# A change to a kernel

A Trainium2 kernel in raw Bass. Each change is traced through the code before it is run; then its result is given, and at the end why.

## The inputs

From the reference program:

~~~python
D_MODEL = 1024
BATCH = 1
SEQ = 256
DEPTH = 2
CTX_LEN = 256
GRID_W = 64
HEAD_DIM = 64
N_Q_HEADS = 8
N_KV_HEADS = 2
GQA_GROUP = N_Q_HEADS // N_KV_HEADS
Q_WIDTH = N_Q_HEADS * HEAD_DIM
KV_WIDTH = N_KV_HEADS * HEAD_DIM
CONV_WIDTH = D_MODEL - Q_WIDTH
CONV_KERNEL = 31
IN_COLS = Q_WIDTH + 2 * KV_WIDTH + 2 * CONV_WIDTH
Q_BLOCK = 128
ROPE_THETA = 10000.0
ATTN_SCALE = HEAD_DIM ** -0.5
PEER_HEADS = 8
PEER_KEYS = 128
PEER_N = PEER_KEYS * PEER_KEYS
PEER_QDIM = 128
PEER_HALF = PEER_QDIM // 2
PEER_TOPK = 16
PEER_CHUNK = 128
EPS = 1e-6
DEPTH_2 = 1
D_MIX = D_MODEL
D_ATTN = D_MIX // 2
N_Q_HEADS_2 = D_ATTN // HEAD_DIM
Q_PER_KV = N_Q_HEADS_2 // N_KV_HEADS
WINDOW = 128
BLOCK = WINDOW
D_SSM = D_MIX - D_ATTN
SSM_GROUP = 16
N_SSM_GROUPS = D_SSM // SSM_GROUP
STATE = 64
D_KV = N_KV_HEADS * HEAD_DIM
D_IN = D_ATTN + 2 * D_KV + D_SSM
D_FF = ((8 * D_MODEL // 3 + 127) // 128) * 128
N_MOD = 9
_drawn_inputs = setup_inputs
def setup_inputs(seed=0):
    out = dict(first_inputs(seed))
    for name, value in second_inputs(seed + 1).items():
        if name != "x":
            out[name + "_2"] = value
    return out
def setup_inputs(seed=0):
    import zlib
    import numpy as np
    out = dict(_drawn_inputs(seed))
    spreads = {}
    factors = {'q_gain': 8.0,
     'k_gain': 8.0,
     'conv_b': 3.409,
     'ln_g': 4.512,
     'ln_b': 4.835,
     'beta_attn': 4.75,
     'beta_conv': 4.914,
     'final_g': 2.85,
     'g_pre_ff1_2': 5.216,
     'g_post_ff1_2': 7.48,
     'g_pre_mix_2': 3.383,
     'g_post_mix_2': 12.21,
     'attn_sinks_2': 16.012,
     'ssm_a_re_2': 64.0,
     'ssm_a_im_2': 36.12,
     'ssm_log_step_2': 44.72,
     'ssm_b_re_2': 51.664,
     'ssm_b_im_2': 58.36,
     'ssm_c_re_2': 57.12,
     'ssm_c_im_2': 53.408,
     'ssm_b_glu_2': 39.808,
     'g_attn_out_2': 23.726,
     'g_ssm_out_2': 26.055,
     'g_pre_ff2_2': 5.677,
     'g_post_ff2_2': 26.998}
    for name, (base, spread) in spreads.items():
        noise = np.random.default_rng([zlib.crc32(name.encode()), seed]).standard_normal(out[name].shape)
        drawn = base * np.exp(spread * noise) if base else spread * noise
        out[name] = __import__('jax').numpy.asarray(drawn.astype(out[name].dtype))
    for name, factor in factors.items():
        out[name] = (out[name] * factor).astype(out[name].dtype)
    return out
~~~

## The kernel

This version passes the check below. Parts that the changes do not touch are left out, as marked.

~~~python
from contextlib import ExitStack
import numpy as np
import concourse.bass as bass
from concourse import mybir
F32 = mybir.dt.float32
F32R = mybir.dt.float32r
U32 = mybir.dt.uint32
ALU = mybir.AluOpType
ACT = mybir.ActivationFunctionType
AX = mybir.AxisListType
M_, AD, SU = ALU.mult, ALU.add, ALU.subtract
RING = 4
# ... lines 13 to 37 left out
    CON["n"] = n
# ... lines 39 to 48 stand in the diff
    def __init__(self, name, sem, book, by=1):
        self.sem, self.by, self.n = sem, by, 0
        self.values = book.values.setdefault(name, {})
    def after(self, *labels):
        self.n += self.by
        self.note(*labels)
        return self.sem
    def note(self, *labels):
        for label in labels:
            self.values[label] = self.n
# ... lines 59 to 62 left out
        self.values, self.bank, self.slot, self.freed, self.buffer, self.low = {}, {}, {}, {}, {}, {}
        self.complete = False
class Waits:
    def __init__(self, engine):
        self.engine, self.met = engine, {}
    def wait_ge(self, signal, label):
        n = signal.at(label)
        if self.met.get(signal, 0) < n:
            self.met[signal] = n
# ... lines 72 to 77 stand in the diff
    def take(self, n):
        v = self.area[:, self.at:self.at + n]
        self.at += n
        assert self.at <= AREA, self.at
        return v
# ... lines 83 to 90 left out
    def __init__(self, tag, q, kT, vtok, groups, lay, bias=None, sinks=None):
# ... lines 92 to 101 left out
        g, _, _, qt = self.todo[n]
# ... lines 103 to 111 left out
class Memory:
    def __init__(self, nc, ctx, A, out, book):
        self.A, self.out, self.book = A, out, book
        def sb(name, n):
            return ctx.enter_context(nc.sbuf_tensor(name, [128, n], F32))
        self.XT = sb("xT", 4096).rearrange("p (k t) -> p k t", k=8)
        fr = ctx.enter_context(nc.sbuf_tensor("fr", [128, 16384], F32R))
# ... lines 119 to 126 stand in the diff
        mods = sb("mods", 2 * 96 + 72)
        self.MOD = [mods[:, 96 * l:96 * l + 96].rearrange("p (m s) -> p m s", s=2) for l in range(2)]
        self.ADA = mods[:, 192:264]
# ... lines 130 to 133 left out
        self.area = sb("area", AREA)
        self.PS = [ctx.enter_context(nc.psum_tensor(f"ps{i}", [128, 512], F32)) for i in range(8)]
        self.w_scratch = nc.dram_tensor("w_scratch", (16, 128, 32, 128), F32, kind="Internal").ap()
        self.g_scratch = nc.dram_tensor("g_scratch", (128, 128, 512), F32, kind="Internal").ap()
        def signal(name, by=1):
            return Signal(name, ctx.enter_context(nc.semaphore(name)), book, by)
        self.pe, self.act, self.dve, self.pool = (signal(f"{e}_done") for e in ("pe", "act", "dve", "pool"))
# ... lines 141 to 148 stand in the diff
        self.mixers = [self.mixer(l) for l in range(2)]
# ... lines 150 to 154 left out
    def v(self, name, j=None, w=1):
        o, n = VEC[name]
        return self.vec[:, o:o + n] if j is None else self.vec[:, o + j:o + j + w]
    def three(self, lhs, rhs, terms):
        return [(lhs(a, k), rhs(b, k)) for k in terms for a, b in ((0, 0), (0, 1), (1, 0))]
# ... lines 160 to 163 left out
    def slot(self, name, n):
        s = self.book.slot.get(name, 0)
        return self.ring[:, s * SLOT:s * SLOT + n]
    def here(self, name):
        return self.landed[self.book.slot.get(name, 0)], ("here", name)
    def tile(self, name, k=8):
        v = self.SR[self.book.buffer.get(name, 0)]
        return [v[:, s, :].rearrange("p (k m) -> p k m", k=k) for s in range(2)]
    def low(self, name):
        return self.pool if self.book.low.get(name) == "pool" else self.dve, ("low", name)
# ... lines 174 to 177 left out
        lay = Lay(self.area)
        b.last = l == 1
        b.Tq = 256 if b.last else 512
        b.streams = BOTH[:1] if b.last else BOTH
# ... lines 182 to 198 left out
        b.half = lambda h, k: (b.OT if h == 0 else b.y)[:, k, 0:b.Tq]
        return b
    def peer(self, l):
        class B:
            pass
        b = B()
        lay = Lay(self.area)
# ... lines 206 to 214 stand in the diff
        b.qT = lay.take(4096).rearrange("p (k t) -> p k t", k=8)
# ... lines 216 to 224 left out
        b.OH = lay.take(8 * 256).rearrange("p (h c q j) -> p h c q j", h=2, c=2, q=4)
# ... lines 226 to 252 stand in the diff
        self.F = lay.take(22 * 256).rearrange("p (m t) -> p m t", m=22)
        self.sg = [lay.take(256) for _ in range(2)]
        self.sqb = self.ACC[:, :, 256:512]
        lay = Lay(self.area)
# ... lines 257 to 274 left out
        XT, ACC = self.XT, self.ACC
# ... lines 276 to 285 left out
def sync_program(e, M):
    A, book, w = M.A, M.book, Waits(e)
    order = []
    def load(name, src, n):
        s = len(order) % RING
        if len(order) >= RING:
            for engine, label in book.freed.get(order[-RING], {}).items():
                w.wait_ge(M.done[engine], label)
        book.slot[name] = s
        order.append(name)
        dst = M.ring[:, s * SLOT:s * SLOT + n]
        if len(src.shape) == 3:
            dst = dst.rearrange("p (k m) -> p k m", k=src.shape[1])
        e.dma_start(dst, src).then_inc(M.landed[s].after(("here", name)), 16)
# ... lines 300 to 305 left out
    def mixer(l):
# ... lines 307 to 311 left out
        for c0 in W4:
            columns(("W", ("o", l), c0), A["w_o"][l], c0)
    def peer(l):
        b = M.peers[l]
# ... lines 316 to 328 stand in the diff
            columns(("W", ("up", n), 256 * c), A[f"w{n}_up"], 256 * c)
# ... lines 330 to 344 left out
    for mh in range(2):
# ... lines 346 to 349 left out
def tensor_program(e, M):
    pe, act, dve, pool, book = M.pe, M.act, M.dve, M.pool, M.book
    w = Waits(e)
    evacuated = [None] * 8
    kept = set()
    own = {}
    turn = [0]
    def bank(label, reader, among=None):
        if among is None:
            while turn[0] % 8 in kept:
                turn[0] += 1
            b = turn[0] % 8
            turn[0] += 1
        else:
            n = own.get(among, 0)
            own[among] = n + 1
            b = among[n % len(among)]
        if evacuated[b] is not None:
            w.wait_ge(*evacuated[b])
        evacuated[b] = reader
        book.bank[label] = b
        return M.PS[b]
    def products(o, pairs):
        for n, (lhs, rhs) in enumerate(pairs):
            ins = e.matmul(o, lhs, rhs, start=(n == 0), stop=(n == len(pairs) - 1))
        return ins
    def transposes(o, xs):
        for j, x in enumerate(xs):
            ins = e.transpose(o[:, 128 * j:128 * j + 128], x, M.c("ident"))
        return ins
# ... lines 380 to 401 left out
        for _ in range(n):
# ... lines 403 to 412 left out
    def squares(tag, n, T, src, lhs="ones"):
# ... lines 414 to 419 left out
    def project(tag, order, width, T, HR, ready, reader, then=lambda m: None):
# ... lines 421 to 516 left out
    def peer(l):
        b = M.peers[l]
        T, HR = b.T, b.HR
# ... lines 520 to 524 left out
        def u_product(a, steps):
            name = ("u", l, a)
            w.wait_ge(dve, ready)
            w.wait_ge(*M.low(name))
            o = bank(("pu", l, a), (act, ("gelu", l, a)))
            kept.add(book.bank[("pu", l, a)])
            v = M.tile(name)
            pairs = M.three(lambda s, k: v[s][:, k, :], lambda s, k: HR[:, s, k, 0:T], range(8))
            for n in range(steps):
                for m in range(24 * n // steps, 24 * (n + 1) // steps):
                    ins = e.matmul(o[:, 0:T], pairs[m][0], pairs[m][1], start=(m == 0), stop=(m == 23))
                if n == steps - 1:
                    ins.then_inc(pe.after(("pu", l, a), ("used", name)), 1)
# ... lines 538 to 546 stand in the diff
                next(filling, None)
# ... lines 548 to 550 left out
        for t in range(T // 128):
            for h4 in range(4):
                o = bank(("rt", l, t, h4), (dve, ("top", l, t, h4)))
                for j in range(4):
                    h, c = 4 * (h4 // 2) + j, h4 % 2
# ... lines 556 to 568 stand in the diff
                o = bank(("ow", l, quad), (act, ("stage", l, quad)))
                for j in range(4):
                    ins = e.matmul(o[:, 128 * j:128 * j + 128], b.OH[:, half, 0, j, :], b.OH[:, half, 1, j, :],
# ... lines 572 to 621 stand in the diff
        for wname, c, i in gate_up():
            m = 2 * c + i
            name = ("w", (wname, n), m)
            w.wait_ge(dve, ("low", "h", ("ff", n), 7))
            w.wait_ge(*M.low(name))
            o = bank((wname, n, m), (act, ("silu", n, m)) if wname == "gate" else (dve, ("F", n, m)))
            v = M.tile(name)
            products(o[:, 0:256], M.three(lambda s, k: v[s][:, k, :], lambda s, k: M.HR[1][:, s, k, 0:256],
                                          range(8))).then_inc(pe.after((wname, n, m), ("used", name)), 1)
        for m in range(8):
# ... lines 632 to 639 left out
            for kh in range(2):
# ... lines 641 to 645 left out
                ins.then_inc(pe.after(("down", n, m, kh)), 1)
# ... lines 647 to 655 left out
        yb = [4, 5]
# ... lines 657 to 682 left out
        for _ in scan:
# ... lines 684 to 686 left out
        for mh in range(2):
# ... lines 688 to 710 left out
def scalar_program(e, M):
    pe, act, dve, pool, book = M.pe, M.act, M.dve, M.pool, M.book
    w = Waits(e)
    A = M.A
    tiles = [0]
    holder = {}
    def ps(label):
        return M.PS[book.bank.get(label, 0)]
    def high(name, x, piece, n_buffers):
        s = tiles[0] % n_buffers
        tiles[0] += 1
        book.buffer[name] = s
        w.wait_ge(*M.here(piece))
        if s in holder:
            w.wait_ge(pe, ("used", holder[s]))
        holder[s] = name
        hi = M.SR[s][:, 0, :]
        if len(x.shape) == 3:
            hi = hi.rearrange("p (k m) -> p k m", k=x.shape[1])
        e.copy(hi, x).then_inc(act.after(("high", name)), 1)
    jobs = [0]
    def mods(n):
        for _ in range(n):
# ... lines 734 to 739 left out
                e.copy(M.mrow[:, 256 * (k % 2):256 * (k % 2) + 256], ps(("row", k))[:, 0:256]).then_inc(
                    act.after(("mrow", k)), 1)
# ... lines 742 to 746 left out
    def root(tag, rstd, n, T, free, eps=0):
# ... lines 748 to 771 left out
        before = None
# ... lines 773 to 779 left out
        def take(m):
            w.wait_ge(pe, ("pj", tag, m))
            e.copy(dst(m), ps(("pj", tag, m))[:, 0:T(m)]).then_inc(act.after(("pj", tag, m)), 1)
# ... lines 783 to 816 left out
    def mixer(l):
# ... lines 818 to 825 left out
        take = out_of(("in", l), lambda m: b.q[:, m, 0:Tq] if m < 4 else (b.kk if m == 4 else b.vT)[:, :], size)
# ... lines 827 to 846 left out
        def take_u(m):
            if m >= 10:
# ... lines 849 to 853 left out
                e.activation(b.tmps[m % 2][:, 0:Tq], ps(("pj", ("in", l), m))[:, 0:Tq], ACT.Sigmoid).then_inc(
# ... lines 855 to 860 left out
        for k in range(4):
            w.wait_ge(dve, ("lng", l, k))
            e.activation(b.y[:, k, 0:Tq], b.y[:, k, 0:Tq], ACT.Silu, bias=M.v(f"ln_b{l}", k)).then_inc(
# ... lines 864 to 867 left out
        before = None
        for m, c0, i in chunks(W4, 1024):
            weight(("o", l), 1024, m, c0, i, 2)
    def peer(l):
        b = M.peers[l]
        T, HR, nsr = b.T, b.HR, b.nsr
# ... lines 874 to 876 left out
        project(("pq", l), W4, 1024, out_of(("pq", l), lambda m: b.qT[:, m, 0:T], lambda m: T), nsr)
        w.wait_ge(*M.here(("keys", l)))
# ... lines 879 to 912 stand in the diff
                for qd in range(4):
                    w.wait_ge(pe, ("ow", l, quad))
                    if n_st >= 2:
                        w.wait_ge(M.w_stored[n_st % 2], ("w", l, n_st - 2))
                    w.wait_ge(dve, ("low", "h", ("peer", l), 7))
                    e.copy(sv[:, :, 4 * qd:4 * qd + 4],
# ... lines 919 to 964 stand in the diff
        w.wait_ge(dve, ("x16",))
        e.activation(g["rr"], g["x"], ACT.Exp).then_inc(act.after(("rr",)), 1)
        w.wait_ge(dve, ("fr",))
        e.activation(g["li"], g["fr"], ACT.Sin).then_inc(act.after(("li",)), 1)
        w.wait_ge(dve, ("y16",))
        e.activation(g["lr"], g["y"], ACT.Sin).then_inc(act.after(("lr",)), 1)
        for s in range(2):
            w.wait_ge(pe, ("bt", s))
            e.copy(M.BT[s], ps(("bt", s))[:, :].rearrange("p (k c m) -> p k c m", k=2, c=2)).then_inc(
                act.after(("bt", s)), 1)
    def feed_forward(n, ready):
        modulated(("ff", n), 256, M.frstd, M.HR[1], ready)
        before = None
        def take(wname, m):
            if wname == "gate":
                w.wait_ge(pe, ("gate", n, m))
                if m >= 2:
                    w.wait_ge(dve, ("F", n, m - 2))
                e.activation(M.sg[m % 2], ps(("gate", n, m))[:, 0:256], ACT.Silu).then_inc(act.after(("silu", n, m)), 1)
# ... lines 984 to 1042 left out
def vector_program(e, M):
    pe, act, dve, pool, book = M.pe, M.act, M.dve, M.pool, M.book
    w = Waits(e)
    def ps(label):
        return M.PS[book.bank.get(label, 0)]
    def tt(o, a, b, op, *labels):
        return e.tensor_tensor(o, a, b, op).then_inc(dve.after(*labels), 1)
# ... lines 1050 to 1053 left out
    def stt(o, a, s, b, op0, op1, *labels):
        return e.scalar_tensor_tensor(out=o, in0=a, scalar=s, in1=b, op0=op0, op1=op1).then_inc(dve.after(*labels), 1)
    def last():
        w.wait_ge(dve, dve.n)
    def low(name, x, piece):
        v = M.SR[book.buffer.get(name, 0)]
        hi, lo = v[:, 0, :], v[:, 1, :]
        if len(x.shape) == 3:
            hi, lo = (y.rearrange("p (k m) -> p k m", k=x.shape[1]) for y in (hi, lo))
        w.wait_ge(act, ("high", name))
        tt(lo, x, hi.bitcast(F32), SU, ("low", name))
        book.low[name] = "dve"
        book.freed.setdefault(piece, {})["dve"] = ("low", name)
# ... lines 1067 to 1069 left out
        for _ in range(n):
# ... lines 1071 to 1075 left out
        _, _, _, bias, dst, _ = M.job(k)
# ... lines 1077 to 1079 left out
    def add_one(x, *labels):
        ts(x, x, 1.0, None, AD, None, *labels)
# ... lines 1082 to 1085 left out
    def modulated(tag, streams, T, mult, add, rstd, HR, gain=None):
# ... lines 1087 to 1115 left out
    def project(tag, order, width, take=lambda m: None):
        before = None
# ... lines 1118 to 1215 left out
        for _ in tap:
# ... lines 1217 to 1233 left out
    def best16(sets):
        for S, W, top, at in sets:
            e.max(top[:, 0:8], S).then_inc(dve.after(), 1)
        n = dve.n
        for j, (S, W, top, at) in enumerate(sets):
            w.wait_ge(dve, n - len(sets) + 1 + j)
            e.match_replace(W, top[:, 0:8], S, -3.0e38).then_inc(dve.after(), 1)
        for S, W, top, at in sets:
            e.max_index(at[:, 0:8], top[:, 0:8], S).then_inc(dve.after(), 1)
        for j, (S, W, top, at) in enumerate(sets):
            w.wait_ge(dve, n + 1 + j)
            e.max(top[:, 8:16], W).then_inc(dve.after(), 1)
        n = dve.n
# ... lines 1247 to 1253 stand in the diff
        for h4 in range(4):
            o = ps(("rt", l, t, h4))
# ... lines 1256 to 1258 left out
            for j in range(4):
                hc = 2 * (4 * (h4 // 2) + j) + h4 % 2
# ... lines 1261 to 1267 stand in the diff
        bj = b.BJ.bitcast(U32).rearrange("p (h r) -> p h r", r=16)
        for h0 in (0, 4):
            cv = b.cand.rearrange("p (h a b) -> p h a b", h=4, a=16)
            last()
            tt(cv, tsv[:, h0:h0 + 4, 0, :].unsqueeze(3).to_broadcast([128, 4, 16, 16]),
# ... lines 1273 to 1279 stand in the diff
        e.tensor_copy(b.mxs, bs[:, :, 0]).then_inc(dve.after(), 1)
# ... lines 1281 to 1290 left out
        for c, (Rf, I) in enumerate(((b.R1f, b.I1), (b.R2f, b.I2))):
            for h0 in (0, 4):
# ... lines 1293 to 1297 left out
                last()
# ... lines 1299 to 1305 stand in the diff
        e.reciprocal(b.sm, b.sm).then_inc(dve.after(), 1)
        last()
        tt(ww, ww, b.sm.unsqueeze(2).to_broadcast([128, 8, 16]), M_, ("ww", l, t))
    def one_hot(l, quad):
        b = M.peers[l]
        half, tok = quad % 2, 4 * quad
        w.wait_ge(act, ("it", l, quad // 32))
        if quad >= 2:
            w.wait_ge(pe, ("ow", l, quad - 2))
# ... lines 1315 to 1319 left out
    def peer(l):
        b = M.peers[l]
        T, HR = b.T, b.HR
# ... lines 1323 to 1326 left out
        modulated(("peer", l), b.streams, T, lambda k, s: M.MOD[l][:, 32 + k, s:s + 1],
# ... lines 1328 to 1340 stand in the diff
        filling = early()
        def fill(n, own=True):
            mine[0] = own
            for _ in range(n):
                next(filling, None)
# ... lines 1346 to 1424 stand in the diff
# ... lines 1425 to 1520 left out
        before = None
        def take(wname, m):
            if wname == "up":
                w.wait_ge(pe, ("up", n, m))
                w.wait_ge(act, ("silu", n, m))
                tt(M.F[:, m, :], M.sg[m % 2], ps(("up", n, m))[:, 0:256], M_, ("F", n, m))
# ... lines 1527 to 1583 left out
        for _ in scan:
# ... lines 1585 to 1605 left out
# ... lines 1606 to 1621 stand in the diff
# ... lines 1622 to 1624 left out
def gpsimd_program(e, M):
    pe, act, dve, pool, book = M.pe, M.act, M.dve, M.pool, M.book
    w = Waits(e)
    A = M.A
    def mixer(l):
        if l == 1:
            w.wait_ge(dve, ("xp", 0, 7))
        e.memset(M.mixers[l].gp, 0.0).then_inc(pool.after(("gp", l)), 1)
    def peer(l):
# ... lines 1634 to 1656 stand in the diff
            for _ in range(n):
# ... lines 1658 to 1668 stand in the diff
                    for g8 in (14, 15):
                        w.wait_ge(M.w_read[g8 % 2], ("w", 0, g8))
# ... lines 1671 to 1719 stand in the diff
def build(nc, A, out, book):
    with ExitStack() as ctx:
        M = Memory(nc, ctx, A, out, book)
# ... lines 1723 to 1775 left out
    I = {k: np.asarray(v) for k, v in inputs.items()}
# ... lines 1777 to 1820 left out
    book = Book()
    for _ in range(2):
        nc = bacc.Bacc("TRN2", target_bir_lowering=False, num_devices=1)
        A = {k: nc.dram_tensor(f"in_{k}", v.shape, mybir.dt.from_np(v.dtype), kind="ExternalInput").ap()
             for k, v in arrays.items()}
# ... lines 1826 to 1829 left out
~~~

## The check

Each version is built for the chip and then run in the instruction-level simulator with its race detector on. The run must end, and the outputs must be finite and agree with the reference within bounds. A version can fail by a data race, a semaphore race, a deadlock, NaN or inf, wrong values, a read of memory that it has not written, or a refusal by the build. The simulator fills memory that was never written with NaN and refuses most reads of bytes that still belong to an earlier tile.

## Change 1, to the kernel above

~~~diff
--- before.py
+++ after.py
@@ -39,10 +39,8 @@
 _con_layout()
 JOBS = range(24)
 FIRST_JOBS = 8
-PARTS = (48, 72)
-PART_AT = [[76 + k for k in range(48)], [42 + k for k in range(72)]]
-EARLY = (74, 38)
-FILL_A, FILL_B, FILL_C, FILL_W = 5, 9, 7, 1
+PARTS = [("mod", m) for m in range(48)] + [("ada", m) for m in range(72)]
+FILLS = ((5, 9, 7, 1), (11, 20, 15, 2))
 LAG = 3
 LEAD, OUT_LAG = 2, 1
 class Signal:
@@ -72,6 +70,8 @@
             self.engine.wait_ge(signal.sem, n)
 def chunks(order, width):
     return [(c // 128 + i, c, i) for c in order for i in range(min(256, width - c) // 128)]
+def pool_skips(l, a):
+    return l == 1 and a % 2 == 1
 class Lay:
     def __init__(self, area, base=0):
         self.area, self.at = area, base
@@ -119,8 +119,7 @@
         self.HR = [fr[:, 0:8192].rearrange("p (s k t) -> p s k t", s=2, k=8),
                    fr[:, 0:4096].rearrange("p (s k t) -> p s k t", s=2, k=8)]
         self.SR = [fr[:, o:o + 2048].rearrange("p (s n) -> p s n", s=2) for o in (8192, 10240, 4096, 6144)]
-        self.AG = [fr[:, 12288 + 2048 * i:14336 + 2048 * i].rearrange("p (s a t) -> p s a t", s=2, a=2)
-                   for i in range(2)]
+        self.AG = [fr[:, 12288 + 1024 * i:13312 + 1024 * i].rearrange("p (s t) -> p s t", s=2) for i in range(4)]
         self.ACC = sb("acc", 4096).rearrange("p (k t) -> p k t", k=8)
         self.con = sb("con", CON["n"])
         self.vec = sb("vec", VEC["n"])
@@ -141,8 +140,8 @@
         self.done = {"pe": self.pe, "act": self.act, "dve": self.dve, "pool": self.pool}
         self.landed = [signal(f"slot{i}_landed", 16) for i in range(RING)]
         self.vec_in, self.con_in, self.x_in = (signal(f"{e}_in", 16) for e in ("vec", "con", "x"))
-        self.w_stored, self.w_read, self.g_stored, self.g_read = (
-            [signal(f"{e}{i}", 16) for i in range(2)] for e in ("w_stored", "w_read", "g_stored", "g_read"))
+        self.w_stored, self.w_read = ([signal(f"{e}{i}", 16) for i in range(2)] for e in ("w_stored", "w_read"))
+        self.g_stored, self.g_read = ([signal(f"{e}{i}", 16) for i in range(4)] for e in ("g_stored", "g_read"))
         self.out_stored = signal("out_stored", 16)
         self.rows_in = signal("rows_in", 16)
         self.part_in = [signal(f"part{i}_in", 16) for i in range(2)]
@@ -206,9 +205,9 @@
         b.T = 256 if l == 1 else 512
         b.HR = self.HR[l]
         b.nsr = 4 if l == 1 else 2
-        b.na = EARLY[l]
         b.streams = BOTH[:1] if l == 1 else BOTH
-        b.GS = [lay.take(512) for _ in range(2)]
+        b.ngs = 4 if l == 1 else 2
+        b.GS = [lay.take(b.T) for _ in range(b.ngs)]
         b.rstd = lay.take(512)
         base = lay.at
         b.iT = lay.take(3 * 512).rearrange("p (c t) -> p c t", c=3)
@@ -226,27 +225,19 @@
         b.stage = [self.ACC[:, 4 * i:4 * i + 4, :].rearrange("p k t -> p (k t)") for i in range(2)]
         b.keys = lay.take(1024).rearrange("p (h k) -> p h k", h=8)
         lay = Lay(self.area, base)
-        b.WG = [lay.take(4096) for _ in range(2)]
-        b.GL = [lay.take(1024).rearrange("p (a t) -> p a t", a=2) for _ in range(2)]
-        b.rows = [lay.take(1024) for _ in range(2 - l)]
-        b.part = [lay.take(1024) for _ in range(2)]
-        b.junk = self.area[:, 0:1024]
-        b.held = b.na // 2 - 1 if l == 0 else 0
-        b.units = []
-        for g in range(65):
-            if g < 64:
-                b.units += [("u", l, 2 * g), ("u", l, 2 * g + 1)]
-            if g >= 1:
-                b.units += [("v", l, g - 1, 0), ("v", l, g - 1, 1)]
-        b.work = [u for u in b.units if u[0] == "v" or u[2] >= b.na]
-        b.ahead = 1 if l == 0 else 2
+        b.WG = [lay.take(8 * b.T) for _ in range(2)]
+        b.GL = [lay.take(2 * b.T).rearrange("p (a t) -> p a t", a=2) for _ in range(4)]
+        flat = self.ACC.rearrange("p k t -> p (k t)")
+        b.Y = [b.WG[0][:, 1024 * i:1024 * i + 1024] for i in range(b.T // 128)]
+        if l == 0:
+            b.rows = [flat[:, 1024 * i:1024 * i + 1024] for i in range(3)]
+            b.part = [lay.take(1024) for _ in range(2)]
+            b.junk = self.area[:, 0:1024]
         return b
-    def u_tile(self, name):
-        _, l, a = name
+    def u_tile(self, l, a):
         return self.slot(("U", l, a // 2), 2048)[:, 1024 * (a % 2):1024 * (a % 2) + 1024]
-    def v_tile(self, name):
-        _, l, g, mh = name
-        return self.slot(("V", l, g), 2048).rearrange("p (a d) -> p a d", a=2)[:, :, 512 * mh:512 * mh + 512]
+    def v_tile(self, l, a):
+        return self.slot(("V", l, a // 2), 2048)[:, 1024 * (a % 2):1024 * (a % 2) + 1024]
     def second(self):
         lay = Lay(self.area)
         self.frstd = lay.take(256)
@@ -316,13 +307,10 @@
         for c0 in W4:
             columns(("W", ("pq", l), c0), A["peer_wq"][l], c0)
         load(("keys", l), A["keysT"][l], 1024)
-        for p in range(b.na // 2):
-            load(("U", l, p), A["peer_uT"][l, p], 2048)
-        for u in b.work:
-            if u[0] == "u" and u[2] % 2 == 0:
-                load(("U", l, u[2] // 2), A["peer_uT"][l, u[2] // 2], 2048)
-            if u[0] == "v" and u[3] == 0:
-                load(("V", l, u[2]), A["peer_v"][l].rearrange("(g a b) d -> g b a d", g=64, a=2)[u[2]], 2048)
+        for g in range(64):
+            load(("U", l, g), A["peer_uT"][l, g], 2048)
+        for g in range(64):
+            load(("V", l, g), A["peer_v"][l].rearrange("(g a b) d -> g b a d", g=64, a=2)[g], 2048)
     def feed_forward(n):
         for c in range(11):
             columns(("W", ("gate", n), 256 * c), A[f"w{n}_gate"], 256 * c)
@@ -538,9 +526,10 @@
                 yield
             kept.discard(book.bank[("pu", l, a)])
         def early():
-            for a in range(b.na):
+            for a in range(128):
                 yield from u_product(a, 4)
                 yield
+        fill_a, fill_b, fill_c, fill_w = FILLS[l]
         filling = early()
         def fill(n):
             for _ in range(n):
@@ -556,13 +545,13 @@
                     ins = e.matmul(o[:, 128 * j:128 * j + 128], b.qT[64 * c:64 * c + 64, h, 128 * t:128 * t + 128],
                                    b.keys[64 * c:64 * c + 64, h, :], start=True, stop=True)
                 ins.then_inc(pe.after(("rt", l, t, h4)), 1)
-                fill(FILL_A)
-            fill(2 * FILL_B)
-            fill(2 * FILL_C)
+                fill(fill_a)
+            fill(2 * fill_b)
+            fill(2 * fill_c)
             w.wait_ge(dve, ("ww", l, t))
             o = bank(("ti", l, t), (act, ("it", l, t)))
             transposes(o, (b.I1, b.I2, b.WW)).then_inc(pe.after(("ti", l, t)), 1)
-            fill(FILL_C)
+            fill(fill_c)
             for _ in range(32):
                 half = quad % 2
                 w.wait_ge(dve, ("oh", l, quad))
@@ -572,50 +561,34 @@
                                    start=True, stop=True)
                 ins.then_inc(pe.after(("ow", l, quad)), 1)
                 quad += 1
-                fill(FILL_W)
+                fill(fill_w)
         for _ in filling:
             pass
         pe.note(("chosen", l))
-        while turn[0] % 8:
-            turn[0] += 1
-        yb = []
-        if l == 1:
-            for m in range(4):
-                bank(("y", l, m), (dve, ("xp", l, 2 * m + 1)))
-                yb.append(book.bank[("y", l, m)])
-            kept.update(yb)
-        for u in b.units:
-            if u[0] == "u":
-                if u[2] >= b.na:
-                    for _ in u_product(u[2], 1):
-                        pass
-                continue
-            _, _, g, mh = u
-            v = M.tile(u, 2)
-            w.wait_ge(*M.low(u))
-            w.wait_ge(dve, ("alow", l, 2 * g + 1))
-            for mi in range(4):
-                m = 4 * mh + mi
-                pairs = M.three(lambda s, a: v[s][:, a, 128 * mi:128 * mi + 128],
-                                lambda s, a: M.AG[g % 2][:, s, a, 0:T], range(2))
-                labels = [("used", u), ("aused", l, g)] if mi == 3 else []
-                if l == 1:
-                    o = M.PS[yb[m // 2]][:, 256 * (m % 2):256 * (m % 2) + 256]
-                    for n, (x, y) in enumerate(pairs):
-                        ins = e.matmul(o, x, y, start=(g == 0 and n == 0 and m % 2 == 0),
-                                       stop=(g == 63 and n == 5 and m % 2 == 1), skip_group_check=True)
-                elif g < b.held:
-                    if g == 0:
-                        bank(("vacc", l, m), (dve if m % 2 == 0 else act, ("vacc", l, m)))
-                    for n, (x, y) in enumerate(pairs):
-                        ins = e.matmul(M.PS[m][:, 0:T], x, y, start=(g == 0 and n == 0),
-                                       stop=(g == b.held - 1 and n == 5), skip_group_check=True)
-                else:
-                    o = bank(("pvv", l, g, m), (dve, ("vadd", l, g, m)))
-                    ins = products(o[:, 0:T], pairs)
-                ins.then_inc(pe.after(("pvv", l, g, m), *labels), 1)
-        for x in yb:
-            kept.discard(x)
+        for tb in range(T // 128):
+            for half in range(2):
+                bank(("y", l, tb, half), (act if half == 0 else dve, ("yout", l, tb, half)), (2 * tb + half,))
+        for a in range(128):
+            name, x = ("v", l, a), M.AG[a % 4]
+            v = M.SR[book.buffer.get(name, 0)]
+            w.wait_ge(*M.low(name))
+            w.wait_ge(dve, ("alow", l, a))
+            for tb in range(T // 128):
+                for r, c in ((0, 0), (0, 1), (1, 0)):
+                    for half in range(2):
+                        ins = e.matmul(M.PS[2 * tb + half][:, :], x[:, r, 128 * tb:128 * tb + 128],
+                                       v[:, c, 512 * half:512 * half + 512], start=(a == 0 and (r, c) == (0, 0)),
+                                       stop=(a == 127 and (r, c) == (1, 0)), skip_group_check=True)
+                if a == 127:
+                    ins.then_inc(pe.after(("y", l, tb), ("used", name), ("vused", l, a)), 1)
+            if a < 127:
+                ins.then_inc(pe.after(("used", name), ("vused", l, a)), 1)
+        for m in range(8):
+            o = bank(("yt", l, m), (dve, ("xp", l, m)), (m,))
+            for tb in range(T // 128):
+                w.wait_ge(act if m < 4 else dve, ("yout", l, tb, m // 4))
+            transposes(o, [b.Y[tb][:, 128 * m:128 * m + 128] for tb in range(T // 128)]).then_inc(
+                pe.after(("yt", l, m)), 1)
         pe.note(("end", "peer", l))
     def feed_forward(n):
         squares(("ff", n), 8, 256, lambda k: M.ACC[:, k, 0:256])
@@ -879,34 +852,45 @@
         e.copy(b.keys, M.slot(("keys", l), 1024).rearrange("p (h k) -> p h k", h=8)).then_inc(act.after(("keys", l)), 1)
         book.freed.setdefault(("keys", l), {})["act"] = ("keys", l)
         def u_high(a):
-            high(("u", l, a), M.u_tile(("u", l, a)), ("U", l, a // 2), nsr)
+            high(("u", l, a), M.u_tile(l, a), ("U", l, a // 2), nsr)
+        def v_high(a):
+            high(("v", l, a), M.v_tile(l, a), ("V", l, a // 2), nsr)
+        def a_high(a):
+            w.wait_ge(dve, ("aw", l, a))
+            if a >= 4:
+                w.wait_ge(pe, ("vused", l, a - 4))
+            e.copy(M.AG[a % 4][:, 0, 0:T], b.GL[(a // 2) % 4][:, a % 2, :]).then_inc(act.after(("ahigh", l, a)), 1)
         def early():
             u_high(0)
-            for a in range(b.na):
-                if a + 1 < b.na:
+            for a in range(128):
+                if a + 1 < 128:
                     u_high(a + 1)
                 for _ in range(4):
                     yield
+                if a == 127:
+                    v_high(0)
+                    a_high(0)
                 w.wait_ge(pe, ("pu", l, a))
-                if a >= 2:
-                    w.wait_ge(M.g_stored[a % 2], ("g", l, a - 2))
-                e.activation(b.GS[a % 2][:, 0:T], ps(("pu", l, a))[:, 0:T], ACT.Gelu).then_inc(
+                if a >= b.ngs:
+                    w.wait_ge(M.g_stored[a % b.ngs], ("g", l, a - b.ngs))
+                e.activation(b.GS[a % b.ngs][:, 0:T], ps(("pu", l, a))[:, 0:T], ACT.Gelu).then_inc(
                     act.after(("gelu", l, a)), 1)
                 yield
+        fill_a, fill_b, fill_c, fill_w = FILLS[l]
         filling = early()
         def fill(n):
             for _ in range(n):
                 next(filling, None)
         quad = 0
         for t in range(T // 128):
-            fill(4 * FILL_A + 2 * FILL_B)
+            fill(4 * fill_a + 2 * fill_b)
             w.wait_ge(dve, ("wsub", l, t))
             e.activation(b.WW, b.WW, ACT.Exp).then_inc(act.after(("wexp", l, t)), 1)
-            fill(2 * FILL_C)
+            fill(2 * fill_c)
             w.wait_ge(pe, ("ti", l, t))
             e.copy(b.iT[:, :, 128 * t:128 * t + 128],
                    ps(("ti", l, t))[:, 0:384].rearrange("p (c t) -> p c t", c=3)).then_inc(act.after(("it", l, t)), 1)
-            fill(FILL_C)
+            fill(fill_c)
             for tb in range(8):
                 n_st = 8 * t + tb
                 sv = b.stage[n_st % 2].rearrange("p (a t) -> p a t", t=16)
@@ -919,46 +903,20 @@
                            ps(("ow", l, quad))[:, :].rearrange("p (t a) -> p a t", t=4)).then_inc(
                                act.after(("stage", l, quad)), 1)
                     quad += 1
-                    fill(FILL_W)
+                    fill(fill_w)
         for _ in filling:
             pass
-        def prepare(u):
-            if u[0] == "u":
-                u_high(u[2])
-            else:
-                high(u, M.v_tile(u), ("V", l, u[2]), nsr)
-        for u in b.work[:b.ahead]:
-            prepare(u)
-        n = 0
-        for u in b.units:
-            early_u = u[0] == "u" and u[2] < b.na
-            if not early_u:
-                if n + b.ahead < len(b.work):
-                    prepare(b.work[n + b.ahead])
-                n += 1
-            if u[0] == "u":
-                a = u[2]
-                g, j = a // 2, a % 2
-                x = b.GL[g % 2][:, j, 0:T]
-                if a == PART_AT[l][0] - 4:
-                    w.wait_ge(M.rows_in, ("rows", l))
-                    for i, y in enumerate(b.rows):
-                        e.activation(y, y, ACT.Silu).then_inc(act.after(("row", l, i)), 1)
-                if not early_u:
-                    w.wait_ge(pe, ("pu", l, a))
-                    if g >= 2:
-                        w.wait_ge(dve, ("alow", l, 2 * g - 3))
-                    e.activation(x, ps(("pu", l, a))[:, 0:T], ACT.Gelu).then_inc(act.after(("gelu", l, a)), 1)
-                w.wait_ge(dve, ("aw", l, a))
-                if g >= 2:
-                    w.wait_ge(pe, ("aused", l, g - 2))
-                e.copy(M.AG[g % 2][:, 0, j, 0:T], x).then_inc(act.after(("ahigh", l, a)), 1)
-            elif l == 0 and u[2] == b.held - 1:
-                for m in range(4 * u[3] + 1, 4 * u[3] + 4, 2):
-                    w.wait_ge(pe, ("pvv", l, u[2], m))
-                    for i in range(2):
-                        w.wait_ge(M.w_stored[i], ("w", l, T // 8 - 2 + i))
-                    e.copy(M.ACC[:, m, 0:T], M.PS[m][:, 0:T]).then_inc(act.after(("vacc", l, m)), 1)
+        for a in range(1, 128):
+            if l == 0 and a == 8:
+                w.wait_ge(M.rows_in, ("rows",))
+                for y in b.rows:
+                    e.activation(y, y, ACT.Silu).then_inc(act.after(("rows",)), 1)
+            v_high(a)
+            a_high(a)
+        w.wait_ge(dve, ("aw", l, 119))
+        for tb in range(T // 128):
+            w.wait_ge(pe, ("y", l, tb))
+            e.copy(b.Y[tb][:, 0:512], M.PS[2 * tb][:, :]).then_inc(act.after(("yout", l, tb, 0)), 1)
     def tables():
         g = M.s16
         e.activation(g["dt"], M.v("log_step"), ACT.Exp).then_inc(act.after(("dt",)), 1)
@@ -1247,7 +1205,7 @@
         for j, (S, W, top, at) in enumerate(sets):
             w.wait_ge(dve, n - len(sets) + 1 + j)
             e.max_index(at[:, 8:16], top[:, 8:16], W).then_inc(dve.after(), 1)
-    def choose(l, t, fill):
+    def choose(l, t, fill, fill_a, fill_b, fill_c):
         b = M.peers[l]
         tsv = b.TS.rearrange("p (h c) r -> p h c r", c=2)
         tiv = b.TIf.rearrange("p (h c) r -> p h c r", c=2)
@@ -1261,7 +1219,7 @@
                 sets.append((o[:, 128 * j:128 * j + 128], b.SW[j][:, 0:128], b.TS[:, hc, :], b.TI[:, hc, :]))
             best16(sets)
             dve.note(("top", l, t, h4))
-            fill(FILL_A, False)
+            fill(fill_a, False)
         last()
         e.tensor_copy(b.TIf, b.TI).then_inc(dve.after(), 1)
         bs = b.BS.rearrange("p (h r) -> p h r", r=16)
@@ -1273,7 +1231,7 @@
                tsv[:, h0:h0 + 4, 1, :].unsqueeze(2).to_broadcast([128, 4, 16, 16]), AD)
             last()
             best16([(b.cand[:, 256 * j:256 * j + 256], b.SW[j], bs[:, h0 + j, :], bj[:, h0 + j, :]) for j in range(4)])
-            fill(FILL_B, False)
+            fill(fill_b, False)
         last()
         ts(b.R1.bitcast(U32), b.BJ.bitcast(U32), 4, None, ALU.logical_shift_right, None)
         ts(b.R2.bitcast(U32), b.BJ.bitcast(U32), 15, None, ALU.bitwise_and, None)
@@ -1299,7 +1257,7 @@
                 tt(e4, e4, tiv[:, h0:h0 + 4, c, :].unsqueeze(2).to_broadcast([128, 4, 16, 16]), M_)
                 last()
                 e.tensor_reduce(I[:, 16 * h0:16 * h0 + 64], ev, AX.X, ALU.add).then_inc(dve.after(), 1)
-            fill(FILL_C)
+            fill(fill_c)
         w.wait_ge(act, ("wexp", l, t))
         e.tensor_reduce(b.sm, ww, AX.X, ALU.add).then_inc(dve.after(), 1)
         last()
@@ -1328,13 +1286,14 @@
                   lambda k, s: M.MOD[l][:, 24 + k, s:s + 1], b.rstd, HR)
         project(("pq", l), W4, 1024)
         def u_low(a):
-            low(("u", l, a), M.u_tile(("u", l, a)), ("U", l, a // 2))
+            low(("u", l, a), M.u_tile(l, a), ("U", l, a // 2))
         mine = [True]
+        fill_a, fill_b, fill_c, fill_w = FILLS[l]
         def early():
-            for a in range(b.na):
+            for a in range(128):
                 yield
                 yield
-                if a + 1 < b.na and mine[0]:
+                if a + 1 < 128 and (mine[0] or pool_skips(l, a + 1)):
                     u_low(a + 1)
                 for _ in range(3):
                     yield
@@ -1346,79 +1305,52 @@
         w.wait_ge(act, ("keys", l))
         u_low(0)
         for t in range(T // 128):
-            choose(l, t, fill)
-            fill(FILL_C)
+            choose(l, t, fill, fill_a, fill_b, fill_c)
+            fill(fill_c)
             for quad in range(32 * t, 32 * t + 32):
                 one_hot(l, quad)
-                fill(FILL_W)
+                fill(fill_w)
         for _ in filling:
             pass
-        def prepare(u):
-            if u[0] == "u":
-                u_low(u[2])
-            else:
-                low(u, M.v_tile(u), ("V", l, u[2]))
+        dve.note(("chosen", l))
         def weigh(a):
-            g, j = a // 2, a % 2
-            x = b.GL[g % 2][:, j, 0:T]
-            wv = b.WG[(a // 8) % 2][:, 0:8 * T].rearrange("p (b a t) -> p a b t", a=8, t=16)[:, a % 8]
-            if a < b.na:
-                w.wait_ge(M.g_read[g % 2], ("g", l, g))
-            else:
-                w.wait_ge(act, ("gelu", l, a))
+            g = a // 2
+            x = b.GL[g % 4][:, a % 2, :].rearrange("p (b t) -> p b t", t=16)
+            wv = b.WG[(a // 8) % 2].rearrange("p (b a t) -> p a b t", a=8, t=16)[:, a % 8]
+            w.wait_ge(M.g_read[g % 4], ("g", l, g))
             w.wait_ge(M.w_read[(a // 8) % 2], ("w", l, a // 8))
-            tt(x.rearrange("p (b t) -> p b t", t=16), x.rearrange("p (b t) -> p b t", t=16), wv, M_, ("aw", l, a))
+            tt(x, x, wv, M_, ("aw", l, a))
+        def a_low(a):
             w.wait_ge(act, ("ahigh", l, a))
-            tt(M.AG[g % 2][:, 1, j, 0:T], x, M.AG[g % 2][:, 0, j, 0:T].bitcast(F32), SU, ("alow", l, a))
-        def part(a):
-            if a not in PART_AT[l]:
-                return
-            m = PART_AT[l].index(a)
-            w.wait_ge(M.part_in[m % 2], ("part", l, m))
-            streams = 2 if l == 0 and m < 16 else 1
-            for s in range(streams):
-                w.wait_ge(act, ("row", l, s))
+            tt(M.AG[a % 4][:, 1, 0:T], b.GL[(a // 2) % 4][:, a % 2, :], M.AG[a % 4][:, 0, 0:T].bitcast(F32), SU,
+               ("alow", l, a))
+        def part(k):
+            kind, m = PARTS[k]
+            w.wait_ge(M.part_in[k % 2], ("part", k))
+            w.wait_ge(act, ("rows",))
+            for i in range(2):
+                w.wait_ge(M.g_stored[i], ("g", 0, 126 + i))
+            for s in range(2 if kind == "mod" and m < 16 else 1):
                 last()
-                e.scalar_tensor_tensor(out=b.junk, in0=b.part[m % 2], scalar=1.0, in1=b.rows[s], op0=M_, op1=M_,
-                                       accum_out=M.MOD[1][:, m, s:s + 1] if l == 0 else M.ADA[:, m:m + 1]).then_inc(
-                                           dve.after(("part", l, m)), 1)
-        dve.note(("chosen", l))
-        for u in b.work[:b.ahead]:
-            prepare(u)
-        n = 0
-        for u in b.units:
-            if u[0] == "v" or u[2] >= b.na:
-                if n + b.ahead < len(b.work):
-                    prepare(b.work[n + b.ahead])
-                n += 1
-            if u[0] == "u":
-                weigh(u[2])
-                part(u[2])
-                continue
-            if l == 1:
-                continue
-            _, _, g, mh = u
-            for m in range(4 * mh, 4 * mh + 4):
-                if g == b.held - 1 and m % 2 == 0:
-                    w.wait_ge(pe, ("pvv", l, g, m))
-                    for i in range(2):
-                        w.wait_ge(M.w_stored[i], ("w", l, T // 8 - 2 + i))
-                    e.tensor_copy(M.ACC[:, m, 0:T], M.PS[m][:, 0:T]).then_inc(dve.after(("vacc", l, m)), 1)
-                if g >= b.held:
-                    w.wait_ge(pe, ("pvv", l, g, m))
-                    if g == b.held:
-                        w.wait_ge(dve if m % 2 == 0 else act, ("vacc", l, m))
-                    else:
-                        w.wait_ge(dve, ("vadd", l, g - 1, m))
-                    tt(M.ACC[:, m, 0:T], M.ACC[:, m, 0:T], ps(("pvv", l, g, m))[:, 0:T], AD, ("vadd", l, g, m))
+                e.scalar_tensor_tensor(out=b.junk, in0=b.part[k % 2], scalar=1.0,
+                                       in1=b.rows[s if kind == "mod" else 2], op0=M_, op1=M_,
+                                       accum_out=M.MOD[1][:, m, s:s + 1] if kind == "mod" else M.ADA[:, m:m + 1]
+                                       ).then_inc(dve.after(("part", k)), 1)
+        for a in range(128):
+            weigh(a)
+            low(("v", l, a), M.v_tile(l, a), ("V", l, a // 2))
+            a_low(a)
+            if l == 0 and a >= 128 - len(PARTS):
+                part(a - (128 - len(PARTS)))
+        w.wait_ge(dve, ("aw", l, 119))
+        for tb in range(T // 128):
+            w.wait_ge(pe, ("y", l, tb))
+            e.tensor_copy(b.Y[tb][:, 512:1024], M.PS[2 * tb + 1][:, :]).then_inc(dve.after(("yout", l, tb, 1)), 1)
         for m in range(8):
-            if l == 1:
-                w.wait_ge(pe, ("pvv", l, 63, 7))
-            else:
-                w.wait_ge(dve, ("vadd", l, 63, m))
+            w.wait_ge(pe, ("yt", l, m))
             for s, (a, z) in b.streams:
-                y = ps(("y", l, m // 2))[:, 256 * (m % 2):256 * (m % 2) + 256] if l == 1 else M.ACC[:, m, a:z]
-                stt(M.XT[:, m, a:z], y, M.MOD[l][:, 40 + m, s:s + 1], M.XT[:, m, a:z], M_, AD, ("xp", l, m))
+                stt(M.XT[:, m, a:z], ps(("yt", l, m))[:, a:z], M.MOD[l][:, 40 + m, s:s + 1], M.XT[:, m, a:z],
+                    M_, AD, ("xp", l, m))
     def tables():
         g = M.s16
         w.wait_ge(act, ("dt",))
@@ -1606,16 +1538,14 @@
     last()
     tt(M.MOD[1][:, :, 0], M.MOD[1][:, :, 0], M.v("b_mod1"), AD)
     tt(M.MOD[1][:, 0:16, 1], M.MOD[1][:, 0:16, 1], M.v("b_mod1", 0, 16), AD)
+    tt(M.ADA, M.ADA, M.v("b_ada"), AD)
     last()
     add_one(M.MOD[1][:, 8:16, :])
     add_one(M.MOD[1][:, 32:40, 0])
+    for j in (1, 4, 7):
+        add_one(M.ADA[:, 8 * j:8 * j + 8])
     mixer(1)
     peer(1)
-    last()
-    tt(M.ADA, M.ADA, M.v("b_ada"), AD)
-    last()
-    for j in (1, 4, 7):
-        add_one(M.ADA[:, 8 * j:8 * j + 8])
     inverse(("final",), M.frstd)
     for k in range(8):
         stt(M.XT[:, k, 0:256], M.XT[:, k, 0:256], M.v("final_g", k), M.frstd, M_, M_, ("final", k))
@@ -1634,23 +1564,24 @@
         b = M.peers[l]
         T = b.T
         mine = [True]
+        fill_a, fill_b, fill_c, fill_w = FILLS[l]
         def early():
-            for a in range(b.na):
+            for a in range(128):
                 yield
                 yield
-                if a + 1 < b.na and mine[0]:
+                if a + 1 < 128 and mine[0] and not pool_skips(l, a + 1):
                     name = ("u", l, a + 1)
                     v = M.SR[book.buffer.get(name, 0)]
                     w.wait_ge(act, ("high", name))
-                    e.tensor_tensor(v[:, 1, :], M.u_tile(name), v[:, 0, :].bitcast(F32), SU).then_inc(
+                    e.tensor_tensor(v[:, 1, :], M.u_tile(l, a + 1), v[:, 0, :].bitcast(F32), SU).then_inc(
                         pool.after(("low", name)), 1)
                     book.low[name] = "pool"
                     book.freed.setdefault(("U", l, (a + 1) // 2), {})["pool"] = ("low", name)
                 yield
                 yield
                 w.wait_ge(act, ("gelu", l, a))
-                e.dma_start(M.g_scratch[a, :, 0:T], b.GS[a % 2][:, 0:T]).then_inc(
-                    M.g_stored[a % 2].after(("g", l, a)), 16)
+                e.dma_start(M.g_scratch[a, :, 0:T], b.GS[a % b.ngs]).then_inc(
+                    M.g_stored[a % b.ngs].after(("g", l, a)), 16)
                 yield
         filling = early()
         def fill(n):
@@ -1658,11 +1589,11 @@
                 next(filling, None)
         for t in range(T // 128):
             mine[0] = True
-            fill(4 * FILL_A + 2 * FILL_B)
+            fill(4 * fill_a + 2 * fill_b)
             mine[0] = False
-            fill(3 * FILL_C)
+            fill(3 * fill_c)
             for tb in range(8):
-                fill(4 * FILL_W)
+                fill(4 * fill_w)
                 n = 8 * t + tb
                 w.wait_ge(act, ("stage", l, 4 * n + 3))
                 if l == 1:
@@ -1671,49 +1602,53 @@
                 e.dma_start(M.w_scratch[:, :, n, :].rearrange("g b x -> b g x"),
                             b.stage[n % 2].rearrange("p (g x) -> p g x", g=16)).then_inc(
                                 M.w_stored[n % 2].after(("w", l, n)), 16)
+        nst = T // 16
+        def load_w(g8):
+            if g8 >= 16:
+                return
+            if g8 >= 2:
+                w.wait_ge(dve, ("aw", l, 8 * g8 - 9))
+            e.dma_start(b.WG[g8 % 2].rearrange("p (b x) -> p b x", x=128), M.w_scratch[g8, :, 0:nst, :]).then_inc(
+                M.w_read[g8 % 2].after(("w", l, g8)), 16)
+        def load_g(g):
+            if g >= 64:
+                return
+            if g >= 4:
+                w.wait_ge(dve, ("alow", l, 2 * g - 7))
+            for a in (2 * g, 2 * g + 1):
+                w.wait_ge(M.g_stored[a % b.ngs], ("g", l, a))
+            e.dma_start(b.GL[g % 4], M.g_scratch[2 * g:2 * g + 2, :, 0:T].rearrange("a b t -> b a t")).then_inc(
+                M.g_read[g % 4].after(("g", l, g)), 16)
+        def load_part(k):
+            if k >= len(PARTS):
+                return
+            if k >= 2:
+                w.wait_ge(dve, ("part", k - 2))
+            kind, m = PARTS[k]
+            e.dma_start(b.part[k % 2], A["w_mod1T" if kind == "mod" else "w_adaT"][128 * m:128 * m + 128, :]).then_inc(
+                M.part_in[k % 2].after(("part", k)), 16)
+        for i in range(2):
+            w.wait_ge(M.w_stored[i], ("w", l, nst - 2 + i))
+        w.wait_ge(pe, ("ow", l, T // 4 - 1))
+        w.wait_ge(dve, ("oh", l, T // 4 - 1))
+        load_w(0)
+        load_w(1)
+        for g in range(4):
+            load_g(g)
+        if l == 0:
+            for i in range(3):
+                e.dma_start(b.rows[i], A["rows"][i]).then_inc(M.rows_in.after(("rows",)), 16)
+            load_part(0)
+            load_part(1)
         for _ in filling:
             pass
-        nst = T // 16
-        def load_w(g8):
-            if g8 < 16:
-                if g8 >= 2:
-                    w.wait_ge(dve, ("aw", l, 8 * g8 - 9))
-                e.dma_start(b.WG[g8 % 2][:, 0:8 * T].rearrange("p (b x) -> p b x", x=128),
-                            M.w_scratch[g8, :, 0:nst, :]).then_inc(M.w_read[g8 % 2].after(("w", l, g8)), 16)
-        def load_g(g):
-            if 2 * g < b.na:
-                if g >= 2:
-                    w.wait_ge(dve, ("alow", l, 2 * g - 3))
-                for a in (2 * g, 2 * g + 1):
-                    w.wait_ge(M.g_stored[a % 2], ("g", l, a))
-                e.dma_start(b.GL[g % 2][:, 0:2, 0:T], M.g_scratch[2 * g:2 * g + 2, :, 0:T].rearrange("a b t -> b a t")
-                            ).then_inc(M.g_read[g % 2].after(("g", l, g)), 16)
-        def load_part(m):
-            if m >= PARTS[l]:
-                return
-            if m >= 2:
-                w.wait_ge(dve, ("part", l, m - 2))
-            e.dma_start(b.part[m % 2], A["w_adaT" if l else "w_mod1T"][128 * m:128 * m + 128, :]).then_inc(
-                M.part_in[m % 2].after(("part", l, m)), 16)
-        for i in range(2):
-            w.wait_ge(M.w_stored[i], ("w", l, nst - 2 + i))
-        w.wait_ge(pe, ("chosen", l))
-        w.wait_ge(dve, ("chosen", l))
-        load_w(0)
-        load_w(1)
-        load_g(0)
-        load_g(1)
-        for i in range(2 - l):
-            e.dma_start(b.rows[i], A["rows"][2 * l + i]).then_inc(M.rows_in.after(("rows", l)), 16)
-        load_part(0)
-        load_part(1)
         for a in range(128):
-            if a in PART_AT[l]:
-                load_part(PART_AT[l].index(a) + 2)
             if a % 8 == 7:
                 load_w(a // 8 + 2)
-            if a % 2 == 1 and a >= 3:
-                load_g(a // 2 + 1)
+            if a % 2 == 1:
+                load_g(a // 2 + 4)
+            if l == 0 and a >= 128 - len(PARTS):
+                load_part(a - (128 - len(PARTS)) + 2)
     for l in range(2):
         mixer(l)
         peer(l)
~~~

### Trace

1. Hunks in diff order.
   - Constants: `PARTS` becomes 120 (kind, m) pairs. `FILLS` is per layer. `pool_skips` is new.
   - `AG`: four tiles of 1024 in `fr`. `g_stored` and `g_read` have four semaphores each.
   - Peer memory: `GS` 2x512 (l=0) or 4x256 (l=1), `WG` 8T, `GL` four tiles, `Y` on `WG[0]`, `rows` on ACC.
   - Sync: all U pieces load, then all V pieces.
   - Tensor: 128 early u products, then y accumulates as [token, d] in banks 2tb+half, then transposes.
   - Scalar, vector: matching order. `part` runs only in l=0, and ADA is finished before `mixer(1)`.
   - Gpsimd: loads are issued before the rest of `filling`.

2. Space.
   - l=0 now takes 1024 + 512 + 8192 + 4x1024 + 2x1024 = 15872 floats.
   - The old sum is 1024 + 512 + 8192 + 2048 + 2048 + 2048 = 15872, so `assert self.at <= AREA` sees the same figure.
   - AG ends at 12288 + 4096 = 16384, the width of `fr`. SR ends at 12288, so there is no overlap.

3. Do the five-step generators still agree?
   - PE: four steps plus one. ACT: four plus one. DVE: two, low, three. Pool: two, low, two, store, one.
   - `low(a+1)` is at step 5a+3 on both DVE and Pool. Own-flags: DVE is False for 4*fill_a + 2*fill_b, then True; Pool is the reverse over the same counts.
   - With `pool_skips`, DVE takes `mine or skips` and Pool `mine and not skips`, so each low is made exactly once.

4. Can larger fills deadlock the choose phase?
   - l=1: PE's 11 steps after `rt(h4)` need DVE lows made in DVE's 11 steps after `top(h4)`, which needs only `rt(h4)`, already issued.
   - ACT passes 4a+2b steps with no wait on `wsub`. Its two fill_c come after `wexp`, and `wsub` precedes DVE's fill_c.
   - In the quads, ow(q) needs oh(q), issued before DVE's fill, and ACT copies the stage before its own fill. Pool's `fill(4 * fill_w)` waits for gelus that ACT reaches with only `w_stored` n-2 outstanding. No cycle.

5. Pool's early loads overwrite iT, qT, OH and keys from `base`. Who may still use them?
   - Before `load_w(0)` Pool waits for both last w stores, `("ow", l, T // 4 - 1)` (127 or 63) and `("oh", l, T // 4 - 1)`. These cover PE's reads and DVE's scratch, and ACT's iT copies precede oh.
   - Apart from `a_high(0)` at a=127, the rest of early uses GS (below base), SR, HR and the ring.
   - `load_g(0..3)` waits for stores 0..7. Pool has taken 364 steps (l=0) or 386 (l=1), so more than 70 stores are issued.

6. End of early. ACT at a=127 does `v_high(0)`, `a_high(0)`, then gelu(127).
   - `a_high(0)` needs aw(0), so DVE must leave its filling. That needs only high(127), made at a=126. weigh(0) needs g_read and w_read, loaded before Pool's remaining stores.
   - `v_high(0)` waits for use of u126 (l=0), a product PE issues without gelu(127). PE's y banks wait for gelu(127), after all u products. The chain ends.

7. GL, WG and AG rotation.
   - `load_g(g)` waits for alow(2g-7), the second row of group g-4. Trip a=1 loads g=4 after alow(1); a=63 loads g=35 after alow(63); a=119 loads g=63; a=121 returns.
   - ACT's reads are covered, since alow waits for ahigh.
   - `load_w` at a=7 waits for aw(7). At a=111 it loads g8=15 after aw(111).
   - `a_high(a)` waits for `("vused", l, a - 4)`, and `a_low` writes AG only after it. weigh's in-place write reaches `a_low` through aw and ahigh, so the same-engine read does not rely on DVE order.
   - On each store semaphore, gelu(a) waits for store a-ngs before store a can go, so two DMAs never share one count. This meets the Trainium skill's DMA warning about two in-flight transfers filling one wait.

8. Rows and parts.
   - Rows occupy ACC 0:3072, over both stages; both last `w_stored` waits precede the DMA.
   - Three DMAs raise `rows_in` to 48. The label holds the final 48, so the wait needs all of them.
   - ACT's silus come before `v_high(8)`, and part(0) waits for the last one.
   - `load_part(2)` is at Pool a=8 after part(0), used at a=10. k=119 loads at a=125 and is used at a=127. No trip starves.
   - Junk is area 0:1024, exactly the two l=0 GS tiles; stores 126 and 127 are awaited, and `last()` orders repeated writes.
   - ada parts use rows[2] and write 72 ADA columns. The `last()` before the bias add covers ADA too, and another precedes its add_one.

9. y accumulation.
   - Operands: AG [128 b, 128 tokens] stationary, V [128 b, 512] moving, output 512 fp32, one bank. l=0 uses 8 banks, l=1 four.
   - The first matmul in each bank, at a=0 and (0,0), has start; all others accumulate. One full-bank group per bank means no other start clears its bits, which is what the Trainium skill's PSUM page asks.
   - `u_product` had discarded every kept bank, and each y bank waits for its last reader first.
   - Terms are hi·hi, hi·lo, lo·hi. V pieces hold a%2 at 1024, matching `v_tile`.

10. Output. Is Y free, and do readers match?
   - WG[0]'s last load is g8=14, a=112..119. Both writers wait for aw(119). Y takes 4096 or 2048 floats, exactly WG[0].
   - ACT reads bank 2tb and DVE 2tb+1 after `("y", l, tb)`, while PE writes the next tb's banks. MATMULs complete in order, so the increment covers both halves.
   - yt(m) waits for the bank's old reader, and for act yout if m<4 (columns 0:512) or dve yout otherwise, for every tb.
   - Neither yout waits for a transpose. The xp stt has one PSUM input, which is legal on VectorE.
   - [token, d] transposed gives [d, token], the layout XT wants.

11. Between layers.
   - DVE's xp follows every part, so later ACC writers waiting on xp follow the rows reads. `w_read` 14 and 15 are awaited before l=1 overwrites `w_scratch`.
   - `g_scratch` is ordered through weigh, xp and the l=1 gelus.
   - Not all of mixer(1)'s first writers of the area are printed.

12. Weighing. No step yields a fault. The riskiest new access is Pool loading WG, GL and part over the routing scratch while early products still run. It is closed by `w.wait_ge(pe, ("ow", l, T // 4 - 1))` with its oh twin. The forecast is that the version passes, with residual risk in the omitted lines.

Verdict before the run: it passes the check (chance of passing: 84 in 100).

### Result

The version passed the check. It also gave the right result on a Trainium2 chip.

## Why change 1 passed

A near version failed with a data race:

~~~text
RaceCondition: Single-core race (core 0)
WRITE(acc) without proper synchronization with prior op READ(acc) which is PE instruction #7919, but this WRITE is only synchronized with PE instructions through #7918.
Prior Instruction I-9682 :  PE Matmult wait:S[dve_done]>=2286 out=[dt.float32@ps1_set:[[512, 128], [1, 128]]] in=[dt.float32@con_set+256:[[1156, 128], [1, 128]], dt.float32@acc_set+128:[[4096, 128], [1, 128]]] start_tensor_calc=True stop_tensor_calc=True is_transpose=True tile_size=(128, 128) tile_position=(0, 0) 
[cut]
~~~

From that version to this one:

~~~diff
--- before.py
+++ after.py
@@ -229,5 +229,5 @@
         b.GL = [lay.take(2 * b.T).rearrange("p (a t) -> p a t", a=2) for _ in range(4)]
         flat = self.ACC.rearrange("p k t -> p (k t)")
-        b.Y = [flat[:, 1024 * i:1024 * i + 1024] for i in range(b.T // 128)]
+        b.Y = [b.WG[0][:, 1024 * i:1024 * i + 1024] for i in range(b.T // 128)]
         if l == 0:
             b.rows = [flat[:, 1024 * i:1024 * i + 1024] for i in range(3)]
@@ -914,8 +914,5 @@
             v_high(a)
             a_high(a)
-        if l == 0:
-            w.wait_ge(dve, ("part", len(PARTS) - 1))
-        for i in range(2):
-            w.wait_ge(M.w_stored[i], ("w", l, T // 16 - 2 + i))
+        w.wait_ge(dve, ("aw", l, 119))
         for tb in range(T // 128):
             w.wait_ge(pe, ("y", l, tb))
@@ -1346,7 +1343,5 @@
             if l == 0 and a >= 128 - len(PARTS):
                 part(a - (128 - len(PARTS)))
-        for i in range(2):
-            w.wait_ge(M.w_stored[i], ("w", l, T // 16 - 2 + i))
-        last()
+        w.wait_ge(dve, ("aw", l, 119))
         for tb in range(T // 128):
             w.wait_ge(pe, ("y", l, tb))
~~~

Y is the placement most easily got wrong: DVE and ACT fill it, and PE's transposes read it back until yt(7). Here `b.Y = [b.WG[0][:, 1024 * i:1024 * i + 1024] ...]` puts it in WG[0], whose last weights serve a = 112 to 119. The writes on both engines come after a wait that covers `("aw", l, 119)`, so those reads have finished.

The near version kept Y in ACC (`flat`). Its message names the reader: a transpose of `acc_set+128`, 128 columns wide, into `ps1`. That is m = 1, tb = 0. The later ACC write was ordered only through PE #7918, likely the last transpose of m = 0. The message does not print the writer. Likely it is an ACC write after the peer that waits only for an early xp label: xp(l, 0) covers yt(0), not yt(1), and `ACC[:, 0, :]` spans floats 0 to 511, which include 128 to 255.

With Y in WG[0] no yt transpose reads ACC, so that pair is gone. Pool's gp memset, one later write whose wait is printed, waits for `("xp", 0, 7)`, behind all eight yt groups. The layout of mixer(1) is not printed.

The deciding rule comes from the message: a write must be ordered after every earlier read of the same bytes.

The trace in hindsight. The forecast was right. Step 10 decided most of it: WG[0] is free after aw(119), Y takes 4096 or 2048 floats, and each yt waits for the half it reads. Recounted and holding: 15872 floats, 364 and 386 Pool steps, load_g at a = 1, 63, 119 and 121, part 119 loaded at a = 125. The trace checked when Y may be written, but not who may overwrite it while the transposes still read; step 11 left that to mixer(1) writers not printed. The pass settles that doubt for the simulator, and the right result on the chip agrees with it.

To carry over. When a result is staged in a reused buffer and read back in pieces, check that the next writer of those bytes waits for the last piece read, since a label for the first piece orders only that one.
